# Turning the first half of the new residual x by Vector-engine block transposes and a DRAM shuffle, in place of TensorE transposes, at the end of each FFN

A Trainium2 kernel in raw Bass, reviewed for correctness before it was run.

## The reference

~~~python
import math
import jax, jax.numpy as jnp
from jax import lax
import numpy as np
D_MODEL = 1024
BATCH = 1
SEQ = 256
DEPTH = 2
HEAD_DIM = 64
V_DIM = 2 * HEAD_DIM
ATTN_W = D_MODEL // 2
N_HEADS = ATTN_W // V_DIM
QK_W = N_HEADS * 2 * HEAD_DIM
CONV_W = D_MODEL // 2
CONV_K = 3
N_CONV_GROUPS = 8
D_FF = (((8 * D_MODEL) // 3 + 255) // 256) * 256
NUM_BUCKETS = 32
MAX_EXACT = NUM_BUCKETS // 2
MAX_DISTANCE = 128
Q_BLOCK = 128
NORM_EPS = 1e-6
SUBLN_EPS = 1e-5
COL_SIZES = (QK_W, QK_W, ATTN_W, CONV_W, CONV_W, CONV_W, D_MODEL, D_MODEL)
IN_COLS = sum(COL_SIZES)
kernel_name = "hybrid_diffattn_shortconv_macaron"
def rmsnorm(x, g, eps=NORM_EPS):
    xf = x.astype(jnp.float32)
    y = xf * lax.rsqrt(jnp.mean(xf * xf, axis=-1, keepdims=True) + eps)
    return (y * g.astype(jnp.float32)).astype(x.dtype)
def swiglu(h, w_gate, w_up, w_down):
    return (jax.nn.silu(h @ w_gate) * (h @ w_up)) @ w_down
def t5_causal_bucket(dist):
    n = jnp.maximum(dist, 0)
    is_small = n < MAX_EXACT
    nf = jnp.maximum(n, MAX_EXACT).astype(jnp.float32)
    large = MAX_EXACT + (jnp.log(nf / MAX_EXACT) / math.log(MAX_DISTANCE / MAX_EXACT)
                         * (NUM_BUCKETS - MAX_EXACT)).astype(jnp.int32)
    large = jnp.minimum(large, NUM_BUCKETS - 1)
    return jnp.where(is_small, n, large)
def diff_attention(q1, q2, k1, k2, v, rel_bias, lam):
    T = q1.shape[2]
    n_blocks = T // Q_BLOCK
    k_pos = jnp.arange(T, dtype=jnp.int32)
    def one_block(i):
        start = i * Q_BLOCK
        q1b = lax.dynamic_slice_in_dim(q1, start, Q_BLOCK, axis=2)
        q2b = lax.dynamic_slice_in_dim(q2, start, Q_BLOCK, axis=2)
        q_pos = start + jnp.arange(Q_BLOCK, dtype=jnp.int32)
        dist = q_pos[:, None] - k_pos[None, :]
        bias = jnp.transpose(rel_bias.astype(jnp.float32)[t5_causal_bucket(dist)], (2, 0, 1))
        visible = dist >= 0
        s1 = jnp.einsum('bhqd,bhkd->bhqk', q1b, k1).astype(jnp.float32) + bias
        s2 = jnp.einsum('bhqd,bhkd->bhqk', q2b, k2).astype(jnp.float32) + bias
        p1 = jax.nn.softmax(jnp.where(visible, s1, -jnp.inf), axis=-1)
        p2 = jax.nn.softmax(jnp.where(visible, s2, -jnp.inf), axis=-1)
        p = (p1 - lam * p2).astype(v.dtype)
        return jnp.einsum('bhqk,bhkd->bhqd', p, v)
    out = lax.map(one_block, jnp.arange(n_blocks, dtype=jnp.int32))
    nb, b, h, qb, dv = out.shape
    return jnp.transpose(out, (1, 0, 3, 2, 4)).reshape(b, nb * qb, h, dv)
def causal_depthwise_conv(u, w):
    c = u.shape[-1]
    return lax.conv_general_dilated(
        u, w[:, None, :].astype(u.dtype), window_strides=(1,), padding=[(CONV_K - 1, 0)],
        dimension_numbers=('NWC', 'WIO', 'NWC'), feature_group_count=c)
def setup_inputs(seed: int = 0) -> dict:
    key = jax.random.key(seed)
    ks = jax.random.split(key, 24)
    nrm = lambda k, shape, fan_in, s=1.0: jax.random.normal(k, shape, jnp.float32) * (s * fan_in ** -0.5)
    gain = lambda k, shape: 1.0 + 0.05 * jax.random.normal(k, shape, jnp.float32)
    return {
        "x": jax.random.normal(ks[0], (BATCH, SEQ, D_MODEL), jnp.float32),
        "norm_ffn1_g": gain(ks[1], (DEPTH, D_MODEL)),
        "ffn1_w_gate": nrm(ks[2], (DEPTH, D_MODEL, D_FF), D_MODEL),
        "ffn1_w_up": nrm(ks[3], (DEPTH, D_MODEL, D_FF), D_MODEL),
        "ffn1_w_down": nrm(ks[4], (DEPTH, D_FF, D_MODEL), D_FF),
        "norm_mix_g": gain(ks[5], (DEPTH, D_MODEL)),
        "w_in": nrm(ks[6], (DEPTH, D_MODEL, IN_COLS), D_MODEL),
        "lambda_q1": 0.1 * jax.random.normal(ks[7], (DEPTH, HEAD_DIM), jnp.float32),
        "lambda_k1": 0.1 * jax.random.normal(ks[8], (DEPTH, HEAD_DIM), jnp.float32),
        "lambda_q2": 0.1 * jax.random.normal(ks[9], (DEPTH, HEAD_DIM), jnp.float32),
        "lambda_k2": 0.1 * jax.random.normal(ks[10], (DEPTH, HEAD_DIM), jnp.float32),
        "subln_g": gain(ks[11], (DEPTH, V_DIM)),
        "rel_bias": 0.5 * jax.random.normal(ks[12], (NUM_BUCKETS, N_HEADS), jnp.float32),
        "conv_w": nrm(ks[13], (DEPTH, CONV_K, CONV_W), CONV_K),
        "w_branch_attn": nrm(ks[14], (DEPTH, ATTN_W, D_MODEL), ATTN_W),
        "w_branch_conv": nrm(ks[15], (DEPTH, CONV_W, D_MODEL), CONV_W),
        "w_out": nrm(ks[16], (DEPTH, D_MODEL, D_MODEL), D_MODEL),
        "norm_ffn2_g": gain(ks[17], (DEPTH, D_MODEL)),
        "ffn2_w_gate": nrm(ks[18], (DEPTH, D_MODEL, D_FF), D_MODEL),
        "ffn2_w_up": nrm(ks[19], (DEPTH, D_MODEL, D_FF), D_MODEL),
        "ffn2_w_down": nrm(ks[20], (DEPTH, D_FF, D_MODEL), D_FF),
        "final_g": gain(ks[21], (D_MODEL,)),
    }
def reference(x, norm_ffn1_g, ffn1_w_gate, ffn1_w_up, ffn1_w_down, norm_mix_g, w_in,
              lambda_q1, lambda_k1, lambda_q2, lambda_k2, subln_g, rel_bias, conv_w,
              w_branch_attn, w_branch_conv, w_out, norm_ffn2_g, ffn2_w_gate, ffn2_w_up,
              ffn2_w_down, final_g):
    B, T, _ = x.shape
    split_idx = list(np.cumsum(COL_SIZES)[:-1])
    q_scale = HEAD_DIM ** -0.5
    for l in range(DEPTH):
        lambda_init = 0.8 - 0.6 * math.exp(-0.3 * l)
        x = x + 0.5 * swiglu(rmsnorm(x, norm_ffn1_g[l]), ffn1_w_gate[l], ffn1_w_up[l], ffn1_w_down[l])
        h = rmsnorm(x, norm_mix_g[l])
        proj = h @ w_in[l]
        q, k, v, c_b, c_c, c_u, g_attn, g_conv = jnp.split(proj, split_idx, axis=-1)
        q = (q * q_scale).reshape(B, T, N_HEADS, 2, HEAD_DIM)
        k = k.reshape(B, T, N_HEADS, 2, HEAD_DIM)
        to_bhtd = lambda a: jnp.transpose(a, (0, 2, 1, 3))
        q1, q2 = to_bhtd(q[..., 0, :]), to_bhtd(q[..., 1, :])
        k1, k2 = to_bhtd(k[..., 0, :]), to_bhtd(k[..., 1, :])
        vh = to_bhtd(v.reshape(B, T, N_HEADS, V_DIM))
        lam = (jnp.exp(jnp.sum(lambda_q1[l].astype(jnp.float32) * lambda_k1[l].astype(jnp.float32)))
               - jnp.exp(jnp.sum(lambda_q2[l].astype(jnp.float32) * lambda_k2[l].astype(jnp.float32)))
               + lambda_init)
        attn = diff_attention(q1, q2, k1, k2, vh, rel_bias, lam)
        attn = rmsnorm(attn, subln_g[l], SUBLN_EPS) * (1.0 - lambda_init)
        y_attn = attn.reshape(B, T, ATTN_W) @ w_branch_attn[l]
        y_conv = (c_b * causal_depthwise_conv(c_c * c_u, conv_w[l])) @ w_branch_conv[l]
        merged = jax.nn.sigmoid(g_attn) * y_attn + jax.nn.sigmoid(g_conv) * y_conv
        x = x + merged @ w_out[l]
        x = x + 0.5 * swiglu(rmsnorm(x, norm_ffn2_g[l]), ffn2_w_gate[l], ffn2_w_up[l], ffn2_w_down[l])
    return rmsnorm(x, final_g)
_drawn_inputs = setup_inputs
def setup_inputs(seed=0):
    import zlib
    import numpy as np
    out = dict(_drawn_inputs(seed))
    spreads = {}
    factors = {'lambda_q2': 5.733}
    for name, (base, spread) in spreads.items():
        noise = np.random.default_rng([zlib.crc32(name.encode()), seed]).standard_normal(out[name].shape)
        drawn = base * np.exp(spread * noise) if base else spread * noise
        out[name] = __import__('jax').numpy.asarray(drawn.astype(out[name].dtype))
    for name, factor in factors.items():
        out[name] = (out[name] * factor).astype(out[name].dtype)
    return out
~~~

## The kernel before

This version passed the check below.

Parts that the change does not touch are left out, as marked.

~~~python
import math
from contextlib import ExitStack, contextmanager
import numpy as np
import concourse.bass as bass
from concourse import mybir
F32 = mybir.dt.float32
F32R = mybir.dt.float32r
ACT = mybir.ActivationFunctionType
ALU = mybir.AluOpType
AX = mybir.AxisListType
P = 128
D_MODEL, SEQ, DEPTH = 1024, 256, 2
HEAD_DIM = 64
V_DIM = 2 * HEAD_DIM
ATTN_W = D_MODEL // 2
N_HEADS = ATTN_W // V_DIM
QK_W = N_HEADS * 2 * HEAD_DIM
CONV_W = D_MODEL // 2
CONV_K = 3
D_FF = (((8 * D_MODEL) // 3 + 255) // 256) * 256
NUM_BUCKETS = 32
MAX_EXACT = NUM_BUCKETS // 2
MAX_DISTANCE = 128
NORM_EPS = 1e-6
SUBLN_EPS = 1e-5
MASKED = -1.0e30
KT = D_MODEL // P
FT = D_FF // P
QT = SEQ // P
PAIR = 2
COLS = PAIR * P
UK = 4
RING = 4
LEAD = 3
WARM, WARM_MORE = 5, 5
ACCS = 2
IN_COLS = 2 * QK_W + ATTN_W + 3 * CONV_W + 2 * D_MODEL
GU_ITERS = FT // PAIR
HALF = D_MODEL // 2
LAST_K = UK * COLS // HALF
LAST_UNITS = FT // LAST_K
LAST_COLS = HALF // 2
ACT_COLS = 448
VK = UK * COLS // ATTN_W
CONV_T = CONV_W // P
HEAD_ITERS = N_HEADS
VALUE_COL = 2 * QK_W
CONV_COLS = tuple(2 * QK_W + ATTN_W + n * CONV_W for n in range(3))
GATE_COL = 2 * QK_W + ATTN_W + 3 * CONV_W
GATE_SETS = 2 * D_MODEL // (2 * COLS)
BRANCH_ITERS = KT // PAIR // 2
OUT_UNITS = KT // (UK * COLS // HALF)
GK = UK * COLS // (2 * COLS)
GU_UNITS = KT // GK
GU_STATIC = 3
SET_STARTS = ((0, 0), (0, 1), (1, 0), (1, 1), (0, 2), (0, 3), (1, 2), (1, 3))
HID_LAST_BUT_ONE, HID_LAST = 3, 6
X_ADDED, X_SQUARED, X_ROUNDED = LAST_UNITS, LAST_UNITS + 1, LAST_UNITS + 2
XPAIRS = KT // PAIR
QUARTER = 32
QUARTERS = P // QUARTER
BIAS_ZERO = SEQ - 1
BIAS_LEN = SEQ + P
P_MIX, P_FFN2, P_NEXT, P_CONV, P_SUBLN = 0, KT, 2 * KT, 3 * KT, 3 * KT + CONV_K * CONV_T
PARS = P_SUBLN + 1
def lambda_init(layer):
    return 0.8 - 0.6 * math.exp(-0.3 * layer)
def bucket_places():
    n = np.arange(SEQ, dtype=np.int32)
    nf = np.maximum(n, MAX_EXACT).astype(np.float32)
# ... lines 71 to 104 left out
def trunk(nc, x, norm_ffn1_g, ffn1_w_gate, ffn1_w_up, ffn1_w_down, norm_mix_g, w_in,
# ... lines 106 to 108 left out
    with ExitStack() as ctx:
        def sb(name, shape, dt=F32):
            return ctx.enter_context(nc.sbuf_tensor(name, [P, *shape], dt))
        def psum(name, shape):
            return ctx.enter_context(nc.psum_tensor(name, [P, *shape], F32))
        def sem(name):
            return ctx.enter_context(nc.semaphore(name))
# ... lines 116 to 140 left out
        newton = sb("newton", [N_HEADS * QT])
        rstd_rows = sb("rstd_rows", [QT, P])
        rstd = sb("rstd", [SEQ])
        out_ms, out_inv, out_rstd, out_step = (sb(n, [QT]) for n in ("out_ms", "out_inv", "out_rstd", "out_step"))
        out_sums = sb("out_sums", [3, QT])
        first_ms = sb("first_ms", [QT])
        set_tok = by_token_at.rearrange("p k n -> p (k n)").rearrange("p (q k t n) -> p q k t n", q=2, k=PAIR, t=QT)
        set_turned_at = [v[:, :, :].rearrange("p k n -> p (k n)") for v in acc_lo]
        conv_raw = [v.rearrange("p k n -> p (k n)") for v in (conv_b, gates[:, 0:4, :], gates[:, 4:KT, :])]
        gate_raw = [v.rearrange("p k n -> p (k n)") for v in (
            gates[:, 0:4, :], gates[:, 4:KT, :], proj[:, 0:4, :], proj[:, 4:8, :])]
        attn_dram = nc.dram_tensor("attn_scratch", (P, N_HEADS * SEQ), F32, kind="Internal").ap()
        conv_dram = [nc.dram_tensor(f"conv_scratch{g}", (P, 2 * PAIR * SEQ), F32, kind="Internal").ap()
                     for g in range(3)]
        gate_dram = [nc.dram_tensor(f"gate_scratch{g}", (P, 2 * PAIR * SEQ), F32, kind="Internal").ap()
                     for g in range(GATE_SETS)]
        KEYS = SEQ + P
        logits, expo = (v[:, :, :].rearrange("p k n -> p (k n)")[:, 0:2 * KEYS].rearrange(
            "p (s k) -> p s k", s=2) for v in (ffn_store, part))
        prob = sb("prob", [KEYS])
        row_max = sb("row_max", [QT, 2])
        neg_max = sb("neg_max", [QT, 2])
        row_sum = sb("row_sum", [QT, 2])
        row_inv = sb("row_inv", [QT, 2])
        lam_inv = sb("lam_inv", [QT])
# ... lines 166 to 192 left out
        hid_dram = [nc.dram_tensor(f"hid_scratch{b}", (P, PAIR * SEQ), F32, kind="Internal").ap() for b in range(2)]
# ... lines 194 to 197 left out
        rows_dram = nc.dram_tensor("rows_scratch", (N_HEADS, BIAS_LEN), F32, kind="Internal").ap()
        bias_rows = proj[:, 0:2 * N_HEADS, :].rearrange("p k n -> p (k n)")[:, 0:N_HEADS * BIAS_LEN] \
            .rearrange("p (h m) -> p h m", h=N_HEADS)
        bias_dram = nc.dram_tensor("bias_scratch", (N_HEADS, P * BIAS_LEN), F32, kind="Internal").ap()
# ... lines 202 to 210 left out
        warm_ps = acc[1][:, 0, 0:P]
        turned_x = [ps_c, ps_d, score[:, 0, :], score[:, 1, :]]
        spread = side[0]
        loaded = [sem(f"loaded{s}") for s in range(RING)]
        x_loaded = [sem(f"x_loaded{b}") for b in range(2)]
        gain_loaded, pars_loaded, lam_loaded, table_loaded = (sem(n) for n in (
            "gain_loaded", "pars_loaded", "lam_loaded", "table_loaded"))
        bias_stored, bias_loaded, out_stored = sem("bias_stored"), sem("bias_loaded"), sem("out_stored")
        hi_split = sem("hi_split")
        hid_turned, hid_out = sem("hid_turned"), sem("hid_out")
        hid_back = [sem(f"hid_back{b}") for b in range(2)]
        set_by_token, set_turned, set_out = sem("set_by_token"), sem("set_turned"), sem("set_out")
        proj_ready = sem("proj_ready")
        conv_back = [sem(f"conv_back{n}") for n in range(3)]
        attn_blocks, attn_out, attn_back = sem("attn_blocks"), sem("attn_out"), sem("attn_back")
        gate_back = [sem(f"gate_back{g}") for g in range(GATE_SETS)]
        lo_split = sem("lo_split")
        used = sem("used")
        acc_copied = sem("acc_copied")
        acc_summed = sem("acc_summed")
        gate_ready, silu_done, hid_ready, hid_hi, hid_lo = (sem(n) for n in (
            "gate_ready", "silu_done", "hid_ready", "hid_hi", "hid_lo"))
        x_new, squared, xm_hi, xm_lo = (sem(n) for n in ("x_new", "squared", "xm_hi", "xm_lo"))
        msq_ready, inv_ready = (sem(n) for n in ("msq_ready", "inv_ready"))
        scored, max_ready, exp_done, prob_ready, prob_turned, prob_copied = (sem(n) for n in (
# ... lines 236 to 269 left out
        def in_quarters(v):
            return v.rearrange("p k (t a n) -> p k t a n", t=QT, a=QUARTERS)
        def set_by_channel(v):
            return v.rearrange("p (j a k t n) -> p j k t a n", j=2, a=QUARTERS, k=PAIR, t=QT)
        def gate_tile(n):
# ... lines 275 to 279 left out
        def _(sp):
# ... lines 281 to 293 left out
            def by_rows(v, n):
                return v.rearrange("p (k h) n -> p k (h n)", k=n)
            def gate_up_unit(wg, wu, l, col, u):
                s = slot[0] % RING
                to = by_rows(raw[:, s, :, :], GK)
# ... lines 299 to 314 left out
            def rows(w, l):
                return w[bass.ds(l, 1)].rearrange("o (k p) n -> p (o k) n", p=P)
            def quarter(w, l, col, n):
                load(rows(w, l)[:, n * UK:(n + 1) * UK, col:col + COLS])
            def by_token(w, l, col, units=range(KT // VK)):
                for k in (u * VK for u in units):
                    s = slot[0] % RING
                    wait(sp, (lo_split, split.now))
                    for n in range(VK):
                        sp.dma_start(by_rows(raw[:, s, :, :], VK)[:, n:n + 1, :], rows(w, l)[
                            :, k + n:k + n + 1, col:col + HALF]).then_inc(loaded[s], 16)
                    split.add()
                    slot[0] += 1
# ... lines 328 to 376 left out
        def _(pool):
# ... lines 378 to 385 left out
            def shuffle(k):
# ... lines 387 to 390 left out
                for a in range(QUARTERS):
                    pool.dma_start(hid_dram[b].rearrange("(b i) (a n) -> a i b n", b=QUARTERS, a=QUARTERS)[a],
                                   turned[b][a * QUARTER:(a + 1) * QUARTER, :].rearrange(
                                       "i (b n) -> i b n", b=QUARTERS)).then_inc(hid_out, 16)
                wait(pool, (hid_out, written.now))
                pool.dma_start(back[b], hid_dram[b]).then_inc(hid_back[b], 16)
            def shuffles(first=0):
                for k in range(first, GU_ITERS):
                    shuffle(k)
            sets_turned = Count()
            sets_out = Count()
            def attn_written(layer):
                pool.wait_ge(attn_blocks, layer)
                for a in range(QUARTERS):
                    pool.dma_start(attn_dram.rearrange("(b i) (a f) -> a i b f", b=QUARTERS, a=QUARTERS)[a],
                                   attn_blocks_at[a * QUARTER:(a + 1) * QUARTER, :].rearrange(
                                       "i (b f) -> i b f", b=QUARTERS)).then_inc(attn_out, 16)
            def half_written(to, j):
                sets_turned.add()
                sets_out.add(16 * QUARTERS)
                pool.wait_ge(set_turned, sets_turned.now)
                for a in range(QUARTERS):
                    pool.dma_start(to.rearrange("(b i) (j a f) -> j a i b f", b=QUARTERS, j=2, a=QUARTERS)[j, a],
                                   set_turned_at[j][a * QUARTER:(a + 1) * QUARTER, :].rearrange(
                                       "i (b f) -> i b f", b=QUARTERS)).then_inc(set_out, 16)
            def shuffle_set(to, back_at, back_sem):
                half_written(to, 0)
                half_written(to, 1)
                pool.wait_ge(set_out, sets_out.now)
                pool.dma_start(back_at, to).then_inc(back_sem, 16)
            def shuffle_mixer(layer):
# ... lines 422 to 425 left out
                for g in range(GATE_SETS):
# ... lines 427 to 430 left out
                    if g == 1:
                        attn_written(layer)
                    pool.wait_ge(set_out, sets_out.now)
                    pool.dma_start(gate_raw[g], gate_dram[g]).then_inc(gate_back[g], 16)
                    if g == 1:
                        pool.wait_ge(attn_out, 16 * QUARTERS * layer)
                        pool.dma_start(attn_back_at, attn_dram).then_inc(attn_back, 16)
            def lam_made():
                pool.wait_ge(lam_exped, 1)
                nc.gpsimd.tensor_tensor(lam_diff[:, :], lam_exp[:, 0, :], lam_exp[:, 1, :],
                                        ALU.subtract).then_inc(lam_diffed, 1)
                pool.wait_ge(lam_diffed, 1)
                for l in range(DEPTH):
# ... lines 444 to 475 left out
            pool.wait_ge(rows_stored, 16)
            pool.dma_start(bias_rows, rows_dram.rearrange("(o h) m -> o h m", o=1).to_broadcast(
                [P, N_HEADS, BIAS_LEN])).then_inc(rows_loaded, 16)
            pool.wait_ge(rows_loaded, 16)
            nc.gpsimd.memset(bias_rows[:, :, BIAS_ZERO + 1:], MASKED).then_inc(bias_rows_ready, 1)
            pool.wait_ge(bias_rows_ready, 1)
            pool.dma_start(bias_dram.rearrange("h (p m) -> p h m", p=P), bias_rows).then_inc(bias_stored, 16)
            pool.wait_ge(bias_stored, 16)
            skewed = bias_dram[:, P - 1:P - 1 + P * (BIAS_LEN - 1)].rearrange("h (p m) -> p h m", p=P)
            pool.dma_start(bias[:, :, 0:SEQ], skewed[:, :, 0:SEQ]).then_inc(bias_loaded, 16)
            pool.dma_start(bias[:, :, SEQ:], skewed[:, :, P:SEQ]).then_inc(bias_loaded, 16)
            pool.wait_ge(bias_loaded, 32)
            shuffle_mixer(1)
            shuffles()
            shuffles()
            shuffle_mixer(2)
            pool.wait_ge(conv_ready, DEPTH)
            pool.dma_start(gain_all, final_g.rearrange("(o d) -> o d", o=1).to_broadcast(
                [P, D_MODEL])).then_inc(gain_all_loaded, 16)
            shuffles()
            pool.wait_ge(gain_all_loaded, 16)
        @block.scalar
        def _(act):
            split = Count()
            loads = Count()
            sets = Count()
            turns = Count(XPAIRS)
            adds = Count()
            norm = Count()
            hidden = Count()
            head = Count()
            layers = Count()
            branch_pairs = Count()
            backs = [Count(), Count()]
            probes = Count()
            turned_sets = Count()
            spare = act.alloc_register("spare")
            slot = [0]
            units_done = Count(RING)
            def hi(tiles=UK):
# ... lines 516 to 528 left out
            def squares(c):
                for t in range(QT):
                    adds.add()
                    wait(act, (x_new, adds.now))
                    square_of(c, t)
            def square_of(c, t):
                nc.scalar.activation(square[:, QT * c + t, :], x_tok[:, t, cols_of(c)], ACT.Square, scale=D_MODEL ** -0.5,
                                     accum_out=norm_sums[:, c, t:t + 1]).then_inc(squared, 1)
            def rounded_x(c, gains):
                for p in (2 * c, 2 * c + 1):
                    turns.add()
                    wait(act, (x_turned, turns.now))
                    for k in range(PAIR):
                        kt = p * PAIR + k
                        last = nc.scalar.activation(xm[:, kt, 0:SEQ], turned_x[p % 2][:, k * SEQ:(k + 1) * SEQ],
                                                    ACT.Copy, scale=cur[:, gains + kt:gains + kt + 1])
                    last.then_inc(xm_hi, 1)
            def norm_root():
                norm.add()
                wait(act, (msq_ready, norm.now))
                nc.scalar.activation(inv[:, :], mean_sq[:, :], ACT.Abs_reciprocal_sqrt).then_inc(inv_ready, 1)
            def have_table(function):
                nc.scalar.activation(table_probe[:, probes.now:probes.now + 1], eps[:, :], function)
                probes.add()
            def last_down():
                for u in range(LEAD, 2 * LAST_UNITS):
                    hi()
                    if u == LEAD + 2:
                        rounded((GU_ITERS - 2) * PAIR, 1)
                    if u == LEAD + LEAD:
# ... lines 559 to 576 left out
                def stored(t):
                    wait(act, (out_rstd_ready, t + 1), (y_first_gained, t + 1))
                    nc.scalar.activation(y_tok[:, t, 0:ACT_COLS], y_gained[:, t, 0:ACT_COLS], ACT.Copy,
                                         scale=out_rstd[:, t:t + 1]).then_inc(y_by_act, 1)
                    act.wait_ge(y_by_act, t + 1)
                    act.dma_start(out[0, t * P:(t + 1) * P, 0:ACT_COLS],
# ... lines 583 to 589 left out
                stored(1)
            def rounded(kt, b, moving=False):
                hidden.add()
                backs[b].add(16)
                wait(act, (hid_back[b], backs[b].now))
                if moving:
                    act.reg_mov(spare, 0)
                nc.scalar.copy(in_quarters(hm[:, at(kt), 0:SEQ]), tokens_last(back[b])).then_inc(hid_hi, 1)
            def silu_of_set(*needs, units=GU_UNITS):
                units_done.add(units)
                wait(act, (used, units_done.now), (acc_summed, sets.now + ACCS), *needs)
                for t in range(QT):
                    nc.scalar.activation(silu[:, t, :], acc[sets.fixed % ACCS][:, t, 0:COLS], ACT.Silu,
                                         scale=rstd_tok[:, t:t + 1]).then_inc(silu_done, 1)
                sets.add()
            def first_gate_up():
# ... lines 606 to 621 left out
            def bias_copy():
                act.wait_ge(bias_spread, 1)
                nc.scalar.copy(head_rows[0:N_HEADS, :], spread[0:N_HEADS, 0:BIAS_LEN]).then_inc(bias_copied, 1)
            def next_units(gains):
                hi()
                squares(1)
# ... lines 628 to 632 left out
            def ffn(gains, next_gains, first=False, last=False):
# ... lines 634 to 642 left out
                else:
# ... lines 644 to 648 left out
                    hi()
                def gate_up(kt, b, moving, units=GU_UNITS):
                    hi()
                    hi()
# ... lines 653 to 666 left out
                    last_down()
                    return
                sets.add(2)
                units_done.add(2 * LAST_UNITS)
                for n in range(2 * LAST_UNITS):
                    hi()
                    if n == HID_LAST_BUT_ONE:
                        rounded((GU_ITERS - 2) * PAIR, 1)
                    if n == HID_LAST:
                        rounded((GU_ITERS - 1) * PAIR, 0)
                    if n == X_SQUARED:
                        squares(0)
                    if n == X_ROUNDED:
                        rounded_x(0, next_gains)
            act.dma_start(gain_rows[0:KT, :], norm_ffn1_g[0].rearrange("(k p) -> k p", p=P)) \
                .then_inc(gain_loaded, 16)
            act.wait_ge(ones_ready, 2)
            have_table(ACT.Silu)
            def pair_hi(p):
                act.wait_ge(x_turned, p + 1)
                for k in range(PAIR):
                    last = nc.scalar.activation(xm[:, p * PAIR + k, 0:SEQ], turned_x[p][:, k * SEQ:(k + 1) * SEQ],
                                                ACT.Copy, scale=first_g[:, p * PAIR + k:p * PAIR + k + 1])
                last.then_inc(xm_hi, 1)
            act.wait_ge(gain_ready, 1)
            pair_hi(0)
# ... lines 693 to 702 left out
            for l in range(DEPTH):
                ffn(P_NEXT, P_MIX, first=l == 0)
                def set_of_tokens(*needs):
                    units_done.add(GU_UNITS)
                    wait(act, (used, units_done.now), (acc_summed, sets.now + ACCS), (set_turned, 2 * turned_sets.now),
                         *needs)
                    turned_sets.add()
                    for t in range(QT):
                        nc.scalar.activation(set_tok[:, :, :, t], acc[sets.fixed % ACCS][:, t, :].rearrange(
                            "p (q k n) -> p q k n", q=2, k=PAIR), ACT.Copy, scale=rstd_tok[:, t:t + 1]).then_inc(set_by_token, 1)
                    sets.add()
                next_units(P_MIX)
# ... lines 715 to 729 left out
                for t in range(QT):
                    nc.scalar.activation(v_tok[:, t, :], score[:, t, :], ACT.Copy,
                                         scale=rstd_tok[:, t:t + 1]).then_inc(v_scaled, 1)
                hi()
                copy_acc(2)
# ... lines 735 to 796 left out
                nc.scalar.activation(attn[:, :, :, :].rearrange("p h t (a n) -> p (h t) a n", a=QUARTERS),
                                     attn_back_at.rearrange("p (a m n) -> p m a n", a=QUARTERS, m=N_HEADS * QT),
                                     ACT.Copy, scale=cur[:, P_SUBLN:P_SUBLN + 1]).then_inc(attn_gained, 1)
                wait(act, (attn_gained, layers.now))
                nc.scalar.copy(mix[:, 0:N_HEADS, 0:SEQ],
# ... lines 802 to 835 left out
        def _(dve):
# ... lines 837 to 857 left out
            def lo(tiles=UK):
                s = slot[0] % RING
                wait(dve, (hi_split, split.now + 1))
                nc.vector.tensor_tensor(w_lo[:, s, 0:tiles, :], raw[:, s, 0:tiles, :], w_hi[:, s, 0:tiles, :],
                                        ALU.subtract).then_inc(lo_split, 1)
                split.add()
                slot[0] += 1
# ... lines 865 to 879 left out
            def new_x(c, factor, units):
# ... lines 881 to 884 left out
                for t in range(QT):
                    x_at = x_tok[:, t, cols_of(c)]
                    nc.vector.scalar_tensor_tensor(out=x_at, in0=bank[:, t, :], scalar=factor, in1=x_at, op0=ALU.mult,
                                                   op1=ALU.add).then_inc(x_new, 1)
                wait(dve, (x_new, adds.now))
                dve.sem_inc(acc_summed, 1)
            def remainder_x(c, gains):
                for p in (2 * c, 2 * c + 1):
                    pair.add()
                    wait(dve, (xm_hi, pair.now))
                    for k in range(PAIR):
                        kt = p * PAIR + k
                        last = nc.vector.scalar_tensor_tensor(
                            out=xm[:, kt, SEQ:2 * SEQ], in0=turned_x[p % 2][:, k * SEQ:(k + 1) * SEQ],
                            scalar=cur[:, gains + kt:gains + kt + 1], in1=xm[:, kt, 0:SEQ].bitcast(F32),
                            op0=ALU.mult, op1=ALU.subtract)
                    last.then_inc(xm_lo, 1)
            def mean_squares():
                norm.add()
                wait(dve, (squared, 2 * QT * norm.now))
                nc.vector.scalar_tensor_tensor(out=mean_sq[:, :], in0=norm_sums[:, 0, :], scalar=NORM_EPS,
                                               in1=norm_sums[:, 1, :], op0=ALU.add,
                                               op1=ALU.add).then_inc(msq_ready, 1)
            def refine(result, start, square):
                t = newton[:, 0:square.shape[1]]
                own(nc.vector.scalar_tensor_tensor(out=t, in0=start, scalar=-0.5, in1=start, op0=ALU.mult,
                                                   op1=ALU.mult))
                own(nc.vector.tensor_tensor(t, t, square, ALU.mult))
                own(nc.vector.scalar_tensor_tensor(out=result, in0=t, scalar=1.5, in1=start, op0=ALU.add,
                                                   op1=ALU.mult))
# ... lines 915 to 918 left out
            def hid_of_set(b):
# ... lines 920 to 931 left out
                nc.vector.transpose(turned[b].rearrange("p (b m n) -> p b m n", b=QUARTERS, m=QT * PAIR),
                                    hid_by_tile.rearrange("p k t (b n) -> p b (k t) n", b=QUARTERS)).then_inc(hid_turned, 1)
                written.add(16 * QUARTERS)
            def remainder(kt, b, moving=False):
                hidden.add()
                h_at = hm[:, at(kt), :]
# ... lines 938 to 941 left out
                wait(dve, (hid_hi, hidden.now))
                nc.vector.tensor_tensor(lo_at, tokens_last(back[b]), hi_at, ALU.subtract).then_inc(hid_lo, 1)
            def last_down():
                stage = split.now - LEAD + RING
# ... lines 946 to 954 left out
                for u in range(LEAD, 2 * LAST_UNITS):
# ... lines 956 to 960 left out
                    if u == LAST_UNITS + LEAD:
                        wait(dve, (used, stage + LAST_UNITS))
                        new_y(0, cols_of(0), 0)
                        new_y(1, cols_of(0), 0)
# ... lines 965 to 1011 left out
            def table_rounded():
# ... lines 1013 to 1016 left out
                nc.vector.tensor_tensor(table_r[NUM_BUCKETS:2 * NUM_BUCKETS, :], table_at,
                                        table_r[0:NUM_BUCKETS, :], ALU.subtract).then_inc(table_ready, 1)
            def next_units(factor, gains):
                new_x(1, factor, split.now - LEAD + RING)
                lo()
# ... lines 1022 to 1028 left out
            def ffn(factor, gains, next_gains, new_layer=None, last=False, first=False):
# ... lines 1030 to 1039 left out
                else:
# ... lines 1041 to 1044 left out
                    lo()
                def gate_up(kt, b, moving):
                    lo()
                    lo()
# ... lines 1049 to 1061 left out
                if first:
                    dve.wait_ge(lam_multiplied, 1)
                    nc.vector.tensor_reduce(lam_sum[:, :], lam_prod[:, :, :].rearrange(
                        "p s (l d) -> p (s l) d", l=DEPTH), AX.X, ALU.add).then_inc(lam_summed, 1)
                if new_layer is not None:
                    dve.wait_ge(pars_ready, DEPTH)
                    nc.vector.tensor_copy(cur[:, :], pars[:, new_layer, :])
                before = split.now - LEAD + RING
                for n in range(2 * LAST_UNITS):
                    if n == X_ADDED:
                        new_x(0, 0.5, before + LAST_UNITS)
                    lo()
                    if n == HID_LAST_BUT_ONE:
                        remainder((GU_ITERS - 2) * PAIR, 1)
                    if n == HID_LAST:
                        remainder((GU_ITERS - 1) * PAIR, 0)
                    if n == X_ROUNDED:
                        remainder_x(0, next_gains)
            dve.sem_inc(used, RING)
            dve.sem_inc(lo_split, RING)
            dve.sem_inc(acc_summed, ACCS)
            dve.sem_inc(pv_read, 1)
            dve.wait_ge(gain_turned, 1)
            nc.vector.tensor_copy(first_g[:, :], gain_ps).then_inc(gain_ready, 1)
            def pair_lo(p):
                dve.wait_ge(xm_hi, p + 1)
                for k in range(PAIR):
                    t = p * PAIR + k
                    last = nc.vector.scalar_tensor_tensor(
                        out=xm[:, t, SEQ:2 * SEQ], in0=turned_x[p][:, k * SEQ:(k + 1) * SEQ],
                        scalar=first_g[:, t:t + 1], in1=xm[:, t, 0:SEQ].bitcast(F32), op0=ALU.mult,
                        op1=ALU.subtract)
                last.then_inc(xm_lo, 1)
            dve.wait_ge(gain_ready, 1)
            pair_lo(0)
# ... lines 1097 to 1103 left out
            for l in range(DEPTH):
                ffn(0.5, P_NEXT, P_MIX, l, first=l == 0)
                def turn_set():
                    turned_sets.add()
                    wait(dve, (set_by_token, QT * turned_sets.now))
                    dve.sem_inc(acc_summed, 1)
                    sets.add()
                    for j in range(2):
                        wait(dve, (set_out, sets_out.now))
                        nc.vector.transpose(
                            set_turned_at[j].rearrange("p (b m n) -> p b m n", b=QUARTERS, m=QT * PAIR),
                            set_tok[:, j].rearrange("p k t (b n) -> p b (k t) n", b=QUARTERS)).then_inc(set_turned, 1)
                    sets_out.add(2 * 16 * QUARTERS)
                def projected(n, summed):
                    nc.vector.tensor_tensor(proj[:, at(n * PAIR), :], summed, wide(rstd[:, :]),
                                            ALU.mult).then_inc(proj_ready, 1)
                next_units(0.5, P_MIX)
                nc.vector.tensor_tensor(rstd_rows[:, :, :], ident[:, :].unsqueeze(1).to_broadcast([P, QT, P]),
# ... lines 1122 to 1214 left out
                nc.vector.tensor_tensor(mix[:, N_HEADS:, SEQ:2 * SEQ], conv, mix[:, N_HEADS:, 0:SEQ],
                                        ALU.subtract).then_inc(mix_lo, 1)
                lo()
                wait(dve, (attn_hi, layers.now))
                nc.vector.tensor_tensor(mix[:, 0:N_HEADS, SEQ:2 * SEQ],
                                        attn[:, :, :, :].rearrange("p h t d -> p h (t d)"),
                                        mix[:, 0:N_HEADS, 0:SEQ], ALU.subtract).then_inc(mix_lo, 1)
                lo()
                turn_set()
                merge_sets = [score, mixed, acc[sets.fixed % ACCS], acc[(sets.fixed + 1) % ACCS]]
                with loop(dve, BRANCH_ITERS, {split: 4, sets: 4, branch_pairs: 2, gated: 2}) as i:
# ... lines 1226 to 1244 left out
                    for j in range(2):
# ... lines 1246 to 1250 left out
                        nc.vector.tensor_tensor(m_at[:, :, SEQ:2 * SEQ], part[:, j * PAIR:(j + 1) * PAIR, :],
                                                m_at[:, :, 0:SEQ], ALU.subtract).then_inc(merged_lo, 1)
                before = split.now - LEAD + RING
                for n in range(2 * OUT_UNITS):
# ... lines 1255 to 1261 left out
        def _(pe):
# ... lines 1263 to 1272 left out
            def by_rows(v, n):
                return v.rearrange("p (k h) n -> p k (h n)", k=n)
            def x_of(kt, t, x=xm):
                return (x[:, kt, a + t * P:a + (t + 1) * P] for a in (0, SEQ))
            def first_products(s, u, lo_x):
                wh = by_rows(w_hi[:, u, :, :], GK)
                for k in range(GK):
                    if lo_x:
                        pe.wait_ge(xm_lo, u + 1)
                    else:
                        wait(pe, (xm_hi, u + 1), (hi_split, u + 1) if u or k else (hi_half, 1))
                    for t in range(QT):
                        nc.tensor.matmul(s[:, t, :], tuple(x_of(u * GK + k, t))[lo_x], wh[:, k],
                                         start=not u and not k and not lo_x, stop=False, skip_group_check=True)
            def first_remainders(s, u):
# ... lines 1288 to 1296 left out
                slot[0] += 1
            def gate_up_unit(s, u, x=xm, made=xm_lo, count=pairs):
                r = slot[0] % RING
                wh, wl = by_rows(w_hi[:, r, :, :], GK), by_rows(w_lo[:, r, :, :], GK)
# ... lines 1301 to 1333 left out
            def new_set(banks=None, ahead=ACCS):
# ... lines 1335 to 1337 left out
                return banks
            def turn_x(c):
                adds.add(QT)
                wait(pe, (x_new, adds.now))
                for p in (2 * c, 2 * c + 1):
                    for k in range(PAIR):
# ... lines 1344 to 1370 left out
            def down(last=False):
# ... lines 1372 to 1383 left out
                for c in range(2):
                    first, s = s, new_set()
                    apart = RING if c and last else 0
                    for u in range(LAST_UNITS):
                        r = slot[0] % RING
                        wait(pe, (hid_lo, hidden.now - (FT - (u + 1) * LAST_K) // PAIR), (hi_split, unit.now + 1),
                             (lo_split, unit.now + 1 + RING))
                        mm = three(s[:, 0, :], r, u, 0)
                        if u < LAST_UNITS - apart:
                            three(s[:, 1, :], r, u, 1).then_inc(used, 1)
                        unit.add()
                        slot[0] += 1
                        if c and u == 1 and not last:
                            turn_x(0)
                    if apart:
                        mm.then_inc(last_block, 1)
                        for u in range(LAST_UNITS - apart, LAST_UNITS - 1):
                            three(s[:, 1, :], (slot[0] + u - LAST_UNITS) % RING, u, 1)
                        u, r = LAST_UNITS - 1, (slot[0] - 1) % RING
                        three(s[:, 1, 0:LAST_COLS], r, u, 1, slice(0, LAST_COLS)).then_inc(last_block, 1)
                        wait(pe, (y_ready, QT))
                        three(first[:, 1, 0:LAST_COLS], r, u, 1, slice(LAST_COLS, HALF), True).then_inc(last_block, 1)
            def ffn(first=False, last=False):
                if first:
                    first_gate_up()
                    gate_up()
                else:
                    next_gate_up()
                gate_up()
                with loop(pe, (GU_ITERS - 1) // 2, {unit: 2 * GU_UNITS, sets: 2}, 1):
                    gate_up()
                    gate_up()
                if first:
                    pe.wait_ge(table_ready, 1)
                    pe.wait_ge(onehot_ready, 1)
                    nc.tensor.matmul(spread[0:N_HEADS, 0:BIAS_LEN], table_r[0:2 * NUM_BUCKETS, :],
                                     onehot_r[0:2 * NUM_BUCKETS, :], start=True, stop=True).then_inc(bias_spread, 1)
                hidden.add(GU_ITERS)
                down(last)
                pairs.add(XPAIRS)
            def warm(n):
                for _ in range(n):
                    nc.tensor.matmul(warm_ps, mean_ones[:, :], mean_ones[:, :], start=True, stop=True)
            def turn_pairs(*pairs_at):
                for b in pairs_at:
                    pe.wait_ge((x_first, x_loaded[0], x_loaded[1], x_loaded[1])[b], 16)
                    for k in range(2):
                        for t in range(QT):
                            col = (k * QT + t) * P
                            kt = 2 * b + k
                            mm = nc.tensor.transpose(turned_x[b][:, col:col + P], x_tok[:, t, kt * P:(kt + 1) * P],
                                                     ident[:, :])
                    mm.then_inc(x_turned, 1)
# ... lines 1437 to 1439 left out
            pe.wait_ge(gain_loaded, 16)
            nc.tensor.transpose(gain_ps, gain_rows[0:KT, :], ident[0:KT, 0:KT]).then_inc(gain_turned, 1)
            turn_pairs(0)
            warm(WARM_MORE)
            pairs.add(XPAIRS)
            for l in range(DEPTH):
# ... lines 1446 to 1475 left out
                for h in range(HEAD_ITERS):
# ... lines 1477 to 1479 left out
                    if h % PAIR == 0:
                        pe.wait_ge(proj_ready, 4 * l + PAIR + h // PAIR + 1)
                    for sm in range(2):
                        half = slice(sm * HEAD_DIM, (sm + 1) * HEAD_DIM)
# ... lines 1484 to 1522 left out
_INS = ["x", "norm_ffn1_g", "ffn1_w_gate", "ffn1_w_up", "ffn1_w_down", "norm_mix_g", "w_in", "lambda_q1",
        "lambda_k1", "lambda_q2", "lambda_k2", "subln_g", "rel_bias", "conv_w", "w_branch_attn",
        "w_branch_conv", "w_out", "norm_ffn2_g", "ffn2_w_gate", "ffn2_w_up", "ffn2_w_down", "final_g"]
def kernel(**inputs):
# ... lines 1527 to 1532 left out
    for name in _INS + ["places"]:
        a = bucket_places() if name == "places" else _np.ascontiguousarray(inputs[name])
        arrays[f"in_{name}_dram"] = a
        args.append(nc.dram_tensor(f"in_{name}_dram", a.shape, _mybir.dt.from_np(a.dtype), kind="ExternalInput").ap())
    out = nc.dram_tensor("out_0_dram", (1, SEQ, D_MODEL), F32, kind="ExternalOutput").ap()
# ... lines 1538 to 1541 left out
~~~

## The change

At the end of every FFN except the last, the first 512 channels of the new x have to be channel-major before the next norm and projection. The change takes that work off TensorE. VectorE transposes 32×32 blocks of `x_tok` into `set_turned_at`, and the GpSimd queue carries them through `x_dram` into `x_raw`, on the path already used for the mixer's token sets. ScalarE and VectorE then round `x_raw` into the high and low parts of `xm`, a half at a time, under the remaining down-projection units.

~~~diff
--- before.py
+++ after.py
@@ -54,9 +54,9 @@
 GU_UNITS = KT // GK
 GU_STATIC = 3
 SET_STARTS = ((0, 0), (0, 1), (1, 0), (1, 1), (0, 2), (0, 3), (1, 2), (1, 3))
 HID_LAST_BUT_ONE, HID_LAST = 3, 6
-X_ADDED, X_SQUARED, X_ROUNDED = LAST_UNITS, LAST_UNITS + 1, LAST_UNITS + 2
+X_ADDED, X_SQUARED, X_BLOCKS, X_ROUNDED = LAST_UNITS, LAST_UNITS + 1, LAST_UNITS + 1, LAST_UNITS + 6
 XPAIRS = KT // PAIR
 QUARTER = 32
 QUARTERS = P // QUARTER
 BIAS_ZERO = SEQ - 1
@@ -149,8 +149,10 @@
         conv_raw = [v.rearrange("p k n -> p (k n)") for v in (conv_b, gates[:, 0:4, :], gates[:, 4:KT, :])]
         gate_raw = [v.rearrange("p k n -> p (k n)") for v in (
             gates[:, 0:4, :], gates[:, 4:KT, :], proj[:, 0:4, :], proj[:, 4:8, :])]
         attn_dram = nc.dram_tensor("attn_scratch", (P, N_HEADS * SEQ), F32, kind="Internal").ap()
+        x_raw = gates[:, KT:KT + 2 * PAIR, :].rearrange("p k n -> p (k n)")
+        x_dram = nc.dram_tensor("x_scratch", (P, 2 * PAIR * SEQ), F32, kind="Internal").ap()
         conv_dram = [nc.dram_tensor(f"conv_scratch{g}", (P, 2 * PAIR * SEQ), F32, kind="Internal").ap()
                      for g in range(3)]
         gate_dram = [nc.dram_tensor(f"gate_scratch{g}", (P, 2 * PAIR * SEQ), F32, kind="Internal").ap()
                      for g in range(GATE_SETS)]
@@ -219,9 +221,9 @@
         hi_split = sem("hi_split")
         hid_turned, hid_out = sem("hid_turned"), sem("hid_out")
         hid_back = [sem(f"hid_back{b}") for b in range(2)]
         set_by_token, set_turned, set_out = sem("set_by_token"), sem("set_turned"), sem("set_out")
-        proj_ready = sem("proj_ready")
+        proj_ready, x_back = sem("proj_ready"), sem("x_back")
         conv_back = [sem(f"conv_back{n}") for n in range(3)]
         attn_blocks, attn_out, attn_back = sem("attn_blocks"), sem("attn_out"), sem("attn_back")
         gate_back = [sem(f"gate_back{g}") for g in range(GATE_SETS)]
         lo_split = sem("lo_split")
@@ -484,11 +486,13 @@
             skewed = bias_dram[:, P - 1:P - 1 + P * (BIAS_LEN - 1)].rearrange("h (p m) -> p h m", p=P)
             pool.dma_start(bias[:, :, 0:SEQ], skewed[:, :, 0:SEQ]).then_inc(bias_loaded, 16)
             pool.dma_start(bias[:, :, SEQ:], skewed[:, :, P:SEQ]).then_inc(bias_loaded, 16)
             pool.wait_ge(bias_loaded, 32)
+            shuffle_set(x_dram, x_raw, x_back)
             shuffle_mixer(1)
-            shuffles()
-            shuffles()
+            for _ in range(2):
+                shuffles()
+                shuffle_set(x_dram, x_raw, x_back)
             shuffle_mixer(2)
             pool.wait_ge(conv_ready, DEPTH)
             pool.dma_start(gain_all, final_g.rearrange("(o d) -> o d", o=1).to_broadcast(
                 [P, D_MODEL])).then_inc(gain_all_loaded, 16)
@@ -499,8 +503,9 @@
             split = Count()
             loads = Count()
             sets = Count()
             turns = Count(XPAIRS)
+            x_backs = Count()
             adds = Count()
             norm = Count()
             hidden = Count()
             head = Count()
@@ -542,8 +547,19 @@
                         kt = p * PAIR + k
                         last = nc.scalar.activation(xm[:, kt, 0:SEQ], turned_x[p % 2][:, k * SEQ:(k + 1) * SEQ],
                                                     ACT.Copy, scale=cur[:, gains + kt:gains + kt + 1])
                     last.then_inc(xm_hi, 1)
+            def rounded_half(j, gains):
+                if j == 0:
+                    x_backs.add(16)
+                    turned_sets.add()
+                wait(act, (x_back, x_backs.now))
+                for k in range(PAIR):
+                    kt = j * PAIR + k
+                    last = nc.scalar.activation(xm[:, kt, 0:SEQ].rearrange("p (t a n) -> p t a n", t=QT, a=QUARTERS),
+                                                set_by_channel(x_raw)[:, j, k], ACT.Copy,
+                                                scale=cur[:, gains + kt:gains + kt + 1])
+                last.then_inc(xm_hi, 1)
             def norm_root():
                 norm.add()
                 wait(act, (msq_ready, norm.now))
                 nc.scalar.activation(inv[:, :], mean_sq[:, :], ACT.Abs_reciprocal_sqrt).then_inc(inv_ready, 1)
@@ -675,10 +691,10 @@
                     if n == HID_LAST:
                         rounded((GU_ITERS - 1) * PAIR, 0)
                     if n == X_SQUARED:
                         squares(0)
-                    if n == X_ROUNDED:
-                        rounded_x(0, next_gains)
+                    if n - X_ROUNDED in range(2):
+                        rounded_half(n - X_ROUNDED, next_gains)
             act.dma_start(gain_rows[0:KT, :], norm_ffn1_g[0].rearrange("(k p) -> k p", p=P)) \
                 .then_inc(gain_loaded, 16)
             act.wait_ge(ones_ready, 2)
             have_table(ACT.Silu)
@@ -898,8 +914,31 @@
                             out=xm[:, kt, SEQ:2 * SEQ], in0=turned_x[p % 2][:, k * SEQ:(k + 1) * SEQ],
                             scalar=cur[:, gains + kt:gains + kt + 1], in1=xm[:, kt, 0:SEQ].bitcast(F32),
                             op0=ALU.mult, op1=ALU.subtract)
                     last.then_inc(xm_lo, 1)
+            def turn_half(j):
+                wait(dve, (set_out, sets_out.now))
+                for k in range(PAIR):
+                    col = (j * PAIR + k) * P
+                    last = nc.vector.transpose(
+                        set_turned_at[j].rearrange("p (b k t n) -> p k b t n", b=QUARTERS, k=PAIR, t=QT)[:, k],
+                        x_tok[:, :, col:col + P].rearrange("p t (b n) -> p b t n", b=QUARTERS))
+                last.then_inc(set_turned, 1)
+                if j == 1:
+                    turned_sets.add()
+                    sets_out.add(2 * 16 * QUARTERS)
+            def remainder_half(j, gains):
+                pair.add()
+                wait(dve, (xm_hi, pair.now))
+                for k in range(PAIR):
+                    kt = j * PAIR + k
+                    for t in range(QT):
+                        hi_at, lo_at = (xm[:, kt, a + t * P:a + (t + 1) * P].rearrange("p (a n) -> p a n", a=QUARTERS)
+                                        for a in (0, SEQ))
+                        last = nc.vector.scalar_tensor_tensor(
+                            out=lo_at, in0=set_by_channel(x_raw)[:, j, k, t], scalar=cur[:, gains + kt:gains + kt + 1],
+                            in1=hi_at.bitcast(F32), op0=ALU.mult, op1=ALU.subtract)
+                last.then_inc(xm_lo, 1)
             def mean_squares():
                 norm.add()
                 wait(dve, (squared, 2 * QT * norm.now))
                 nc.vector.scalar_tensor_tensor(out=mean_sq[:, :], in0=norm_sums[:, 0, :], scalar=NORM_EPS,
@@ -1074,10 +1113,12 @@
                     if n == HID_LAST_BUT_ONE:
                         remainder((GU_ITERS - 2) * PAIR, 1)
                     if n == HID_LAST:
                         remainder((GU_ITERS - 1) * PAIR, 0)
-                    if n == X_ROUNDED:
-                        remainder_x(0, next_gains)
+                    if n - X_BLOCKS in range(2):
+                        turn_half(n - X_BLOCKS)
+                    if n - X_ROUNDED in range(2):
+                        remainder_half(n - X_ROUNDED, next_gains)
             dve.sem_inc(used, RING)
             dve.sem_inc(lo_split, RING)
             dve.sem_inc(acc_summed, ACCS)
             dve.sem_inc(pv_read, 1)
@@ -1392,10 +1433,8 @@
                         if u < LAST_UNITS - apart:
                             three(s[:, 1, :], r, u, 1).then_inc(used, 1)
                         unit.add()
                         slot[0] += 1
-                        if c and u == 1 and not last:
-                            turn_x(0)
                     if apart:
                         mm.then_inc(last_block, 1)
                         for u in range(LAST_UNITS - apart, LAST_UNITS - 1):
                             three(s[:, 1, :], (slot[0] + u - LAST_UNITS) % RING, u, 1)
@@ -1419,8 +1458,9 @@
                     nc.tensor.matmul(spread[0:N_HEADS, 0:BIAS_LEN], table_r[0:2 * NUM_BUCKETS, :],
                                      onehot_r[0:2 * NUM_BUCKETS, :], start=True, stop=True).then_inc(bias_spread, 1)
                 hidden.add(GU_ITERS)
                 down(last)
+                adds.add(QT)
                 pairs.add(XPAIRS)
             def warm(n):
                 for _ in range(n):
                     nc.tensor.matmul(warm_ps, mean_ones[:, :], mean_ones[:, :], start=True, stop=True)
~~~

## The check

The check is the build for the chip, then a run in the instruction-level simulator with its race detector on. The run must end, and the outputs must be finite and agree with the reference within bounds. The ways it can end:

A. it passes
B. a data race: two accesses to the same memory (SBUF, PSUM or DRAM) that nothing orders, a PSUM bank conflict among them
C. a semaphore race: a wait that different increments can meet, or an increment or clear that is not ordered with a wait and can change what the wait sees
D. deadlock or hang: instructions wait on each other for ever, whether the build finds the cycle, the simulator stops, or the run times out
E. NaN or inf turns up in an output or on the way
F. wrong values: finite, but they differ from the reference by more than the check allows
G. a read of memory that was never written or still holds another tile's data, or an access out of bounds
H. the build refuses the kernel: no space, an operand or instruction that the hardware rules do not allow, or a check of the builder such as low-precision accumulation
I. the chip stops the program with an error

## The review, before the run

**Data path.** `turn_half(j)` reads `x_tok` columns `(j * PAIR + k) * P`. These are 0–255 and 256–511, the half that `new_x(0, ...)` finished at n = 11, where VectorE also waits on its own `x_new`. The Trainium skill's VectorE page says the engine transposes 32×32 blocks only, so the move across quarters must come from the DMAs.

The output view `p (b k t n)` matches `turn_set`'s `p (b m n)` with m = (k t). `set_by_channel(x_raw)[:, j, k]` is `p t a n`, which matches the `xm` view. Shapes and layouts are safe.

**`set_turned_at`.** VectorE waits `(set_out, sets_out.now)` before writing. Pool waits for `set_turned` before reading. Each half gives one increment of `set_turned` and 64 of `set_out`, and both sides count this the same way. Later writers follow `x_back`, through ScalarE or through `xm_hi`. Safe.

**`x_dram` and `x_raw`.** The next write of `x_dram` follows `set_turned`, which follows `xm_hi`, which follows `x_back`. `x_raw` is `gates[:, 8:12]`. Its declaration and aliases are not shown, so an overlap with storage live in `down` cannot be ruled out.

**Trips.** Pool calls `shuffle_set(x_dram, ...)` three times, for the three FFNs that are not last. `x_backs` grows by 16 each time. Safe.

**`xm_hi`, `xm_lo`, `x_turned`, `x_new`.** There are still two increments of `xm_hi` and `xm_lo` per first half. `turn_x(0)` and `rounded_x(0)` leave together, so `x_turned` stays in step. The new `adds.add(QT)` in TensorE's `ffn` replaces the one lost with `turn_x(0)`. Safe.

**First-layer order on Pool.** The x shuffle stands behind `pool.wait_ge(bias_loaded, 32)`, while ScalarE now needs `x_back` at n = 17. This holds only if ScalarE's `bias_copy` comes before that point. That call site is not shown.

**`turned_sets` on ScalarE.** It bounds `(set_turned, 2 * turned_sets.now)`. The x set adds two to `set_turned`, so the new `turned_sets.add()` in `rounded_half` is correct.

**`turned_sets` on VectorE, the place that deserves the least trust.** Here the counter has a different partner. `turn_set` does `turned_sets.add()` and then `wait(dve, (set_by_token, QT * turned_sets.now))`. The visible code increments `set_by_token` only in ScalarE's `set_of_tokens`, by QT = 2 per mixer set. The x set has no by-token stage and adds nothing to it. Yet `turn_half` runs `turned_sets.add()` at j == 1.

With numbers, in the first layer:

- After the first FFN, VectorE's `turned_sets` is 1, `set_turned` is 2 and `set_by_token` is 0.
- ScalarE's first `set_of_tokens` waits for `set_turned` ≥ 2, passes, and raises `set_by_token` to 2.
- VectorE's first `turn_set` makes `turned_sets` 2 and waits for `set_by_token` ≥ 4.
- ScalarE's second `set_of_tokens` waits for `set_turned` ≥ 4. Only that blocked `turn_set` can provide it.

Neither engine can move. Pool waits in `half_written` for `set_turned`, and TensorE soon runs out of freed accumulators. Even if ScalarE ran ahead, the last set of the mixer would lack two increments. No hunk touches `turn_set`, and none adds increments of `set_by_token`. `sets_out` needed its addition, because the x set really raises `set_out`; `turned_sets` on VectorE did not.

**Numerics.** The high part is still x·g rounded and the low part is x·g minus it, now read from SBUF. Nothing new.

**Build.** The transposes use three free dimensions, as `turn_set`'s do. All operands start at partition 0.

The stall comes at the first mixer set. Only a race in the x shuffle of the first FFN, through an unseen alias, could be reported earlier.

A 4%, B 6%, C 1%, D 84%, E 0.5%, F 2%, G 1%, H 1%, I 0.5%

Forecast: D

## The result

The version deadlocked.

~~~text
DeadlockException: Deadlock detected!
simulate(): machine quiescent with 43 timeline(s) still parked — deadlock:
  core 0 I-1135: parked on SemWait { wait: SyncWait { sync_type: semaphore, id: 119, ant_name: Some("set_turned"), wait_mode: sem_ge_imm, wait_value: Some(3), wait_reg: None }, receive_overhead_ns: 8 }
  core 0 I-1982: parked on DeviceAcquire { device: Engine { engine: Activation, component: WAIT_STAGE }, role: OTHER, parts: DeviceParts { mask: 65535, mode: 0 } }
  core 0 I-1982: parked on SemWait { wait: SyncWait { sync_type: semaphore, id: 149, ant_name: Some("max_ready"), wait_mode: sem_ge_imm, wait_value: Some(2), wait_reg: None }, receive_overhead_ns: 8 }
  core 0 I-1983: parked on DeviceAcquire { device: Engine { engine: Activation, component: WAIT_STAGE }, role: OTHER, parts: DeviceParts { mask: 65535, mode: 0 } }
  core 0 I-1984: parked on DeviceAcquire { device: Engine { engine: Activation, component: WAIT_STAGE }, role: OTHER, parts: DeviceParts { mask: 65535, mode: 0 } }
  core 0 I-1985: parked on DeviceAcquire { device: Engine { engine: Activation, component: WAIT_STAGE }, role: OTHER, parts: DeviceParts { mask: 65535, mode: 0 } }
  core 0 I-1987: parked on DeviceAcquire { device: Engine { engine: Activation, component: WAIT_STAGE }, role: OTHER, parts: DeviceParts { mask: 65535, mode: 0 } }
  core 0 I-260: parked on SemWait { wait: SyncWait { sync_type: semaphore, id: 133, ant_name: Some("lo_split"), wait_mode: sem_ge_imm, wait_value: Some(90), wait_reg: None }, receive_overhead_ns: 0 }
  core 0 I-3665: parked on SemWait { wait: SyncWait { sync_type: semaphore, id: 118, ant_name: Some("set_by_token"), wait_mode: sem_ge_imm, wait_value: Some(4), wait_reg: None }, receive_overhead_ns: 11 }
  core 0 I-6296: parked on DeviceAcquire { device: Engine { engine: PE, component: WAIT_STAGE }, role: OTHER, parts: DeviceParts { mask: 65535, mode: 0 } }
  core 0 I-6296: parked on SemWait { wait: SyncWait { sync_type: semaphore, id: 133, ant_name: Some("lo_split"), wait_mode: sem_ge_imm, wait_value: Some(90), wait_reg: None }, receive_overhead_ns: 29 }
  core 0 I-6297: parked on DeviceAcquire { device: Engine { engine: PE, component: WAIT_STAGE }, role: OTHER, parts: DeviceParts { mask: 65535, mode: 0 } }
  core 0 I-6298: parked on DeviceAcquire { device: Engine { engine: PE, component: WAIT_STAGE }, role: OTHER, parts: DeviceParts { mask: 65535, mode: 0 } }
  core 0 I-6299: parked on DeviceAcquire { device: Engine { engine: PE, component: WAIT_STAGE }, role: OTHER, parts: DeviceParts { mask: 65535, mode: 0 } }
[cut]
~~~

## The repair

A later version passed the same check. Against the failing version:

~~~diff
--- before.py
+++ after.py
@@ -918,19 +918,18 @@
             def turn_half(j):
                 wait(dve, (set_out, sets_out.now))
                 for k in range(PAIR):
                     col = (j * PAIR + k) * P
                     last = nc.vector.transpose(
                         set_turned_at[j].rearrange("p (b k t n) -> p k b t n", b=QUARTERS, k=PAIR, t=QT)[:, k],
                         x_tok[:, :, col:col + P].rearrange("p t (b n) -> p b t n", b=QUARTERS))
                 last.then_inc(set_turned, 1)
                 if j == 1:
-                    turned_sets.add()
                     sets_out.add(2 * 16 * QUARTERS)
             def remainder_half(j, gains):
                 pair.add()
                 wait(dve, (xm_hi, pair.now))
                 for k in range(PAIR):
                     kt = j * PAIR + k
                     for t in range(QT):
                         hi_at, lo_at = (xm[:, kt, a + t * P:a + (t + 1) * P].rearrange("p (a n) -> p a n", a=QUARTERS)
                                         for a in (0, SEQ))
~~~

## Why

**The fault.** One Vector-engine counter was advanced for work that never raises the semaphore it counts. The line is in `turn_half`, under `if j == 1:`, and reads `turned_sets.add()`.

On that engine the visible use of `turned_sets` is in `turn_set`, which runs `turned_sets.add()` and then `wait(dve, (set_by_token, QT * turned_sets.now))`. Its partner is ScalarE's `set_of_tokens`, whose loop over `t` ends in `.then_inc(set_by_token, 1)`, so QT = 2 per mixer set. The new x set is read straight from `x_tok` and has no by-token copy, so it adds nothing to `set_by_token`.

**The arithmetic.** The first FFN leaves the VectorE counter at 1, with `set_turned` at 2 from the two halves.

- The first `turn_set` of the mixer makes the counter 2 and asks for 2 × 2 = 4. The message shows this wait: I-3665 on `set_by_token`, value 4.
- Pool has passed `half_written` twice for the x set. Its next call makes `sets_turned` 3. I-1135 is parked on `set_turned`, value 3.

**The cycle in code order.**

- ScalarE runs its first `set_of_tokens`, which needs `set_turned` ≥ 2 and raises `set_by_token` to 2. Later it waits for `max_ready` ≥ 2. A second `set_of_tokens` lies beyond that.
- VectorE has its first `turn_set`, and the work that yields the missing `max_ready` lies beyond it.

VectorE waits for a second pair of `set_by_token` increments, which stands behind ScalarE's `max_ready` wait. ScalarE (I-1982) waits for `max_ready`, which stands behind VectorE's `turn_set`. Even without that wait, the second `set_of_tokens` would need `set_turned` ≥ 4, and only the blocked `turn_set` could provide it.

The other semaphore waits shown follow. TensorE's I-6296 and also I-260 are parked on `lo_split` ≥ 90, and VectorE's `lo()` raises that semaphore.

**What is inferred.** The code around `max_ready` and the calls of `set_of_tokens` are left out above. That VectorE produces `max_ready`, and that `set_by_token` stood at exactly 2, is inferred. VectorE runs in order. The repaired version, with the same ScalarE code, gets through the first `turn_set`. So ScalarE must supply two increments before its `max_ready` wait. The list of parked instructions is also cut.

**The repair.** It deletes the one line `turned_sets.add()` from `turn_half` and changes nothing else. The first `turn_set` then asks for 2, which the first `set_of_tokens` gives, and each later set adds 2 on both sides.

This cures the fault and does not merely silence the check. The wait still demands both token tiles of its own set.

**What stays.** `sets_out.add(2 * 16 * QUARTERS)` is right, because the x set's DMAs really raise `set_out` by 2 × 64 = 128. ScalarE's own `turned_sets.add()` in `rounded_half` is right, because that counter is compared with `set_turned`, which the x set raises by 2. The changed placement (`X_BLOCKS`, `X_ROUNDED`), `x_raw`, `x_dram` and `adds.add(QT)` are untouched by the repair and passed with it.

## On a chip

It would do harm on a chip: a `set_by_token` wait that no increment can meet leaves the engines waiting on each other until the execute times out. This rests on the code's counts and on the Trainium skill's page "Debugging Trainium Hangs", which lists an unsatisfiable set of semaphore waits among the causes of a hang; not run on a chip.

## The review in hindsight

The review named the faulty line, the wait value and the letter. The deciding step was to ask, for each engine separately, which semaphore its `turned_sets` is compared with: "Here the counter has a different partner." The same name is right to advance on ScalarE and wrong on VectorE. The wait it worked out, `set_by_token` ≥ 4, is in the message; the value 2 that it stands against is not printed there and is inferred.

Two details were off. The review said "ScalarE's second `set_of_tokens` waits for `set_turned` ≥ 4. Only that blocked `turn_set` can provide it." Both sentences hold, but the review took this as where ScalarE stops. The message shows ScalarE parked earlier, on `max_ready` ≥ 2. That wait lies in lines left out above, so the review could not have placed it; it could have said that ScalarE stops at that point at the latest. The review also said "TensorE soon runs out of freed accumulators"; the message shows TensorE parked on `lo_split` ≥ 90 instead. The cause and the outcome are unchanged.

Two doubts it left open, a possible alias of `x_raw` and the shuffle placed behind `bias_loaded`, were closed by the repaired run, which passed with both unchanged.

## What to carry to other kernels

When a new stage reuses part of an existing handshake, list every counter it advances and, engine by engine, the semaphore that counter is compared with. Check that the new stage really raises that semaphore by the amount the counter stands for, and that each semaphore the stage does raise has its counters advanced on every engine that waits on it. Counters with one name on two engines can have different partners: here `turned_sets` stood for `set_turned` on ScalarE and for `set_by_token` on VectorE.
